# A change to a kernel

A Trainium2 kernel in Tile for eight cores. Each change is traced through the code before it is run; then its result is given, and at the end why.

## The inputs

From the reference program:

~~~python
D_MODEL = 1024
BATCH = 1
SEQ = 512
DEPTH = 1
CHUNK = 64
Q_BLOCK = 128
MEM_LEN = 256
HEAD_DIM = 64
BR_W = 512
N_BRANCH = 4
A_HEADS = BR_W // (2 * HEAD_DIM)
F_HEADS = BR_W // HEAD_DIM
CONV_W = BR_W
CONV_K = 31
SC_W = BR_W
SC_K = 3
IN_COLS = 3 * BR_W + (3 * BR_W + F_HEADS) + 2 * CONV_W + 3 * SC_W
X_HEADS = 4
X_HEAD_DIM = 128
X_W = X_HEADS * X_HEAD_DIM
D_FF = 2816
FFN_K = 3
EPS = 1e-6
kernel_name = "hybrid_parallel_gated_streaming_encoder"
_drawn_inputs = setup_float32
def setup_float32(seed: int = 0) -> dict:
    key = jax.random.key(0)
    ks = iter(jax.random.split(key, 48))
    L, D = DEPTH, D_MODEL
    def nrm(shape, scale):
        return jax.random.normal(next(ks), shape, jnp.float32) * scale
    def gain(shape):
        return 1.0 + nrm(shape, 0.05)
    return {
        "x": nrm((BATCH, SEQ, D), 1.0),
        "mem": nrm((BATCH, MEM_LEN, D), 1.0),
        "norm_mix_pre": gain((L, D)),
        "norm_mix_post": gain((L, D)),
        "w_in": nrm((L, D, IN_COLS), D ** -0.5),
        "b_fgt": 2.0 + nrm((L, F_HEADS), 0.1),
        "lam_q1": nrm((L, HEAD_DIM), 0.1),
        "lam_k1": nrm((L, HEAD_DIM), 0.1),
        "lam_q2": nrm((L, HEAD_DIM), 0.1),
        "lam_k2": nrm((L, HEAD_DIM), 0.1),
        "diff_norm": gain((L, 2 * HEAD_DIM)),
        "b_glu": nrm((L, 2 * CONV_W), 0.02),
        "conv_dw": nrm((L, CONV_K, CONV_W), CONV_K ** -0.5),
        "conv_dw_b": nrm((L, CONV_W), 0.02),
        "conv_ln_g": gain((L, CONV_W)),
        "conv_ln_b": nrm((L, CONV_W), 0.02),
        "sc_w": nrm((L, SC_K, SC_W), SC_K ** -0.5),
        "w_branch": nrm((L, N_BRANCH, BR_W, D), BR_W ** -0.5),
        "w_gate": nrm((L, D, N_BRANCH * D), D ** -0.5),
        "b_gate": nrm((L, N_BRANCH * D), 0.02),
        "w_out": nrm((L, D, D), D ** -0.5),
        "norm_x_pre": gain((L, D)),
        "norm_x_post": gain((L, D)),
        "norm_mem": gain((L, D)),
        "w_xq": nrm((L, D, X_W), D ** -0.5),
        "w_xkv": nrm((L, D, 2 * X_W), D ** -0.5),
        "w_xo": nrm((L, X_W, D), X_W ** -0.5),
        "norm_ffn_pre": gain((L, D)),
        "norm_ffn_post": gain((L, D)),
        "w_up": nrm((L, D, 2 * D_FF), D ** -0.5),
        "ffn_dw": nrm((L, FFN_K, 2 * D_FF), FFN_K ** -0.5),
        "ffn_dw_b": nrm((L, 2 * D_FF), 0.02),
        "w_down": nrm((L, D_FF, D), D_FF ** -0.5),
    }
def setup_float32(seed=0):
    import zlib
    import numpy as np
    out = dict(_drawn_inputs(seed))
    spreads = {}
    factors = {'b_fgt': 40.664,
     'lam_q1': 200.0,
     'lam_k2': 200.0,
     'b_glu': 7.569,
     'conv_dw_b': 4.499,
     'conv_ln_g': 2.99,
     'conv_ln_b': 8.0,
     'b_gate': 8.0,
     'ffn_dw_b': 4.171,
     'diff_norm': 3.879,
     'lam_k1': 8.0}
    for name, (base, spread) in spreads.items():
        noise = np.random.default_rng([zlib.crc32(name.encode()), seed]).standard_normal(out[name].shape)
        drawn = base * np.exp(spread * noise) if base else spread * noise
        out[name] = __import__('jax').numpy.asarray(drawn.astype(out[name].dtype))
    for name, factor in factors.items():
        out[name] = (out[name] * factor).astype(out[name].dtype)
    return out
def setup_inputs():
    return {k: jnp.asarray(v).astype(jnp.bfloat16) for k, v in setup_float32(0).items()}
~~~

## The kernel

This version passes the check below. Parts that the changes do not touch are left out, as marked.

~~~python
from concourse import mybir
import concourse.bass as bass
BF = mybir.dt.bfloat16
F32 = mybir.dt.float32
A = mybir.AluOpType
ACTF = mybir.ActivationFunctionType
AX = mybir.AxisListType
G = [list(range(8))]
EPS = 1e-6
SH = ("core_a", "core_b", "hbm")
def input_shard_spec():
    return {
# ... lines 13 to 21 left out
def kernel(tc, ins, outs):
    nc = tc.nc
    V, S, P, T, SY = nc.vector, nc.scalar, nc.gpsimd, nc.tensor, nc.sync
    out = outs[0]
    x, mem = ins["x"][0], ins["mem"][0]
    w_in, w_gate, w_up = ins["w_in"][0], ins["w_gate"][0], ins["w_up"][0]
# ... lines 28 to 33 left out
    def after(i, j):
        tc.add_manual_dep(i.ins, j.ins.name, dep_sync, reason="pace")
    def order(i, j):
        tc.add_manual_dep(i.ins, j.ins.name, dep_order, reason="order")
# ... lines 38 to 47 left out
                return i
            return call
    V, S, T = Pinned(nc.vector), Pinned(nc.scalar), Pinned(nc.tensor)
    from contextlib import ExitStack
    with ExitStack() as es:
        C = es.enter_context(tc.sbuf_pool(name="c", bufs=1))
# ... lines 54 to 61 stand in the diff
            return PM.tile(list(shape), dt, tag="mm", name="mm")
        def sc_(shape=(128, 512), dt=F32):
            return PA.tile(list(shape), dt, tag="sc", name="sc")
        def tp(shape=(128, 1024), dt=BF):
            return PT.tile(list(shape), dt, tag="tp", name="tp")
        def sm(shape=(128, 512), dt=F32):
            return PS.tile(list(shape), dt, tag="sm", name="sm")
        warm = C.tile([128, 512], BF, name="warm")
        V.memset(warm[:], 0.0)
        ident = C.tile([128, 128], BF, name="ident")
        P.memset(ident[:], 1.0)
        P.affine_select(out=ident[:], in_=ident[:], pattern=[[-1, 128]], compare_op=A.is_equal, fill=0.0, base=0, channel_multiplier=1)
        epsc = C.tile([128, 1], F32, name="epsc")
        V.memset(epsc[:], EPS)
        prow = C.tile([64, 128], BF, name="prow")
        V.memset(prow[:], 0.0)
# ... lines 78 to 80 left out
        csall = K.tile([128, 8, 2, 256], BF, name="csall")
# ... lines 82 to 87 left out
        cc = es.enter_context(tc.collective(
            replica_groups=G, sems=10,
            shared_outs=[stall[:], csall[:], afall[:], xkvall[:], mixT[:], hfall[:], rsb[:], finall[:]]))
        def send(sem, dst, src, acq, **kw):
            inc = cc.remote_dma_broadcast_einops(dst, src, remote_sem=cc.sems[sem], **kw)
            t = cc.last_trigger
# ... lines 94 to 99 stand in the diff
        w_in_r = w_in.rearrange("(k p) c -> p k c", p=128)
        base = (spid // 4) * 1536 + (spid % 4) * 128
        def load_qkv(i):
            SY.dma_start(out=wqkv[:, :, i * 128:(i + 1) * 128], in_=w_in_r[:, :, bass.ds(base + i * 512, 128)])
        load_qkv(2)
        SY.dma_start(out=wqkv[:, :, 384:386], in_=w_in_r[:, :, bass.ds((spid % 4) * 2 + 3072, 2)])
# ... lines 106 to 108 left out
        SY.dma_start(out=bft[:], in_=ins["b_fgt"][:, bass.ds((spid % 4) * 2, 2)].to_broadcast([128, 2]))
        crow = C.tile([48, 64], BF, name="crow")
        SY.dma_start(out=crow[32:34, :], in_=ins["b_glu"][0].rearrange("(u c) -> u c", u=2)[:, bass.ds(spid * 64, 64)])
        wcs = W.tile([128, 8, 5, 64], BF, name="wcs")
        def load_cs(i):
            SY.dma_start(out=wcs[:, :, i, :], in_=w_in_r[:, :, bass.ds(spid * 64 + (3080 + i * 512), 64)])
        load_cs(0)
        load_cs(1)
        SY.dma_start(out=prow[32:36, :], in_=ins["b_gate"][0].rearrange("(n c) -> n c", n=4)[:, bass.ds(spid * 128, 128)])
        for i in range(2, 5):
            load_cs(i)
        wg = W.tile([128, 8, 4, 128], BF, name="wg", tag="w2")
        wg_r = w_gate.rearrange("(k p) c -> p k c", p=128)
        pace = []
        for n in range(4):
            pace.append(SY.dma_start(out=wg[:, :, n, :], in_=wg_r[:, :, bass.ds(spid * 128 + n * 1024, 128)]))
# ... lines 125 to 127 left out
        pace.append(SY.dma_start(out=wxkv[:], in_=ins["w_xkv"][0].rearrange("(k p) c -> p k c", p=128)))
        wbr = ins["w_branch"][0]
# ... lines 130 to 135 left out
        bup = ins["ffn_dw"][0]
        bub = ins["ffn_dw_b"][0]
        for gv in range(2):
            for kt in range(3):
                w = 128 if kt < 2 else 96
                SY.dma_start(out=prow2[gv * 9 + kt * 3: gv * 9 + kt * 3 + 3, 0:w],
# ... lines 142 to 149 stand in the diff
        P.affine_select(out=mask2[:, 1, :], in_=mask2[:, 1, :], pattern=[[-1, 128]], compare_op=A.is_ge, fill=-1e30, base=0, channel_multiplier=1)
        vm2 = C.tile([128, 2, 2, 128], BF, name="vm2")
        P.memset(vm2[:], 1.0)
        P.memset(vm2[:, 1, 0, 64:128], 0.0)
        P.memset(vm2[:, 1, 1, 0:64], 0.0)
        ftab = C.tile([128, 2], F32, name="ftab")
        P.memset(ftab[:, 0:1], 0.0)
        P.memset(ftab[:, 1:2], 1.0)
        tri = C.tile([128, 512], F16, name="tri")
        P.memset(tri[:], 1.0)
        P.affine_select(out=tri[:, 0:128], in_=tri[:, 0:128], pattern=[[1, 128]], compare_op=A.is_ge, fill=0.0, base=0, channel_multiplier=-1)
        mhalf = C.tile([128, 4], F32, name="mhalf")
        P.memset(mhalf[:], -0.5)
        onef = C.tile([1, 128], F32, name="onef")
        P.memset(onef[:], 1.0)
        ones1k = C.tile([128, 128], F32, name="ones1k")
        P.memset(ones1k[:], 1.0 / 1024)
        P.dma_start(out=crow[0:31, :], in_=ins["conv_dw"][0])
        P.dma_start(out=crow[31:32, :], in_=ins["conv_dw_b"][:])
        P.dma_start(out=crow[34:35, :], in_=ins["conv_ln_g"][:])
        P.dma_start(out=crow[35:36, :], in_=ins["conv_ln_b"][:])
        P.dma_start(out=crow[36:39, :], in_=ins["sc_w"][0])
        lamt = C.tile([1, 4, 64], BF, name="lamt")
        for i, n in enumerate(("lam_q1", "lam_k1", "lam_q2", "lam_k2")):
            P.dma_start(out=lamt[:, i, :], in_=ins[n][:])
        P.dma_start(out=prow[36:37, :], in_=ins["diff_norm"][:])
        P.dma_start(out=prow[8:16, :], in_=ins["norm_mem"][0].rearrange("(k p) -> k p", p=128))
        P.dma_start(out=prow[16:24, :], in_=ins["norm_x_pre"][0].rearrange("(k p) -> k p", p=128))
        P.dma_start(out=prow[24:32, :], in_=ins["norm_ffn_pre"][0].rearrange("(k p) -> k p", p=128))
        identf = C.tile([128, 128], F32, name="identf")
        V.tensor_copy(identf[:], ident[:])
        pairs = C.tile([128, 64], F32, name="pairs")
        V.tensor_tensor(pairs[:], identf[:, 0:64], identf[:, 64:128], A.add)
        pair = C.tile([128, 2, 64], F32, name="pair")
        V.tensor_scalar(pair[:], pairs[:].unsqueeze(1).to_broadcast([128, 2, 64]), 1.0 / 1024, None, A.mult)
        s16 = C.tile([128, 16], F32, name="s16")
        V.tensor_reduce(s16[:], identf[:].rearrange("p (r j) -> p j r", j=16), AX.X, A.add)
# ... lines 187 to 190 left out
        pw = mm()
# ... lines 192 to 195 left out
        hT = W.tile([128, 8, 512], BF, name="hT", tag="w4")
        xn = K.tile([128, 4, 1024], BF, name="xn", tag="b1")
# ... lines 198 to 202 left out
        gmix = C.tile([128, 8], F32, name="gmix")
        def rstd(dst, src, **kw):
            S.activation(dst, src, ACTF.Ln, bias=epsc[:], **kw)
            return S.activation(dst, dst, ACTF.Exp, scale=-0.5)
        def tt(t):
            return slice(t * 128, (t + 1) * 128)
        def square(t):
            sqj = R.tile([128, 1024], BF, name="sqj", tag="st%d" % (t % 2))
            if t % 2 == 0:
                S.activation(sqj[:], xs[:, t, :], ACTF.Square, accum_out=ss[:, t:t + 1])
            else:
                V.tensor_tensor_reduce(sqj[:], xs[:, t, :], xs[:, t, :], 1.0, 0.0, A.mult, A.add, ss[:, t:t + 1])
        def scale(t):
            rstd(rs[:, t:t + 1], ss[:, t:t + 1], scale=1.0 / 1024)
        def xnorm(t):
# ... lines 218 to 236 stand in the diff
            V.tensor_copy(fg[:, 2 * b:2 * b + 2, :], pvs[b][:, :, 128:130])
        def vevict(b):
            V.tensor_tensor(v0[:, 2 * b:2 * b + 2, :], pvs[b][:, :, 0:128], vm[:, 0:1, :].to_broadcast([128, 2, 128]), A.mult)
            V.tensor_tensor(v1[:, 2 * b:2 * b + 2, :], pvs[b][:, :, 0:128], vm[:, 1:2, :].to_broadcast([128, 2, 128]), A.mult)
        pqk = [sc_(), sc_()]
        def qk(i, t0, t1):
            cols = slice(t0 * 128, t1 * 128)
            for k in range(8):
                T.matmul(pqk[i][:, cols], lhsT=wqkv[:, k, i * 128:(i + 1) * 128], rhs=hT[:, k, cols], start=(k == 0), stop=(k == 7),
                         skip_group_check=True)
        square(0)
        square(1)
        scale(0)
# ... lines 250 to 293 stand in the diff
        V.scalar_tensor_tensor(fa[:], f1[:], -1.0, f1[:], A.mult, A.max)
        fe = C.tile([128, 4, 2], F32, name="fe")
        S.activation(fe[:], fa[:], ACTF.Exp, scale=-1.0)
        fl = C.tile([128, 4, 2], F32, name="fl")
        lnop = S.activation(fl[:], fe[:], ACTF.Ln, bias=1.0)
        V.tensor_scalar(f1[:], f1[:], 0.0, None, A.min)
# ... lines 300 to 333 stand in the diff
            for c in range(2):
# ... lines 335 to 342 stand in the diff
                V.tensor_tensor_reduce(st[:, 0:L], sct[i][c][:, 0:L], cb[:, c, 0:L], -0.125, 3e38, A.add, A.min, nmx[:, c:c + 1])
                S.activation(pe[:, c, 0:L], st[:, 0:L], ACTF.Exp, bias=nmx[:, c:c + 1], scale=-1.0, accum_out=rsum[:, c:c + 1])
        ptst = {}
        def a_turn(i):
            for c in range(2):
                ptp = tp([128, 4, 128])
                for j in range(i + 1):
                    T.transpose(ptp[:, j, :], pet[i][:, c, j * 128:(j + 1) * 128], ident[:])
                ptst[i, c] = pts = R.tile([128, 4, 128], BF, name="pts%d" % c)
                if c == 0:
                    V.tensor_copy(pts[:, 0:i + 1, :], ptp[:, 0:i + 1, :])
                else:
                    S.copy(pts[:, 0:i + 1, :], ptp[:, 0:i + 1, :])
        def a_values(i):
            avt[i] = av = sm([128, 2, 128])
            for c in range(2):
                vv = (v0, v1)[c]
                for j in range(i + 1):
                    T.matmul(av[:, c, :], lhsT=ptst[i, c][:, j, :], rhs=vv[:, j, :], start=(j == 0), stop=(j == i))
        def a_norm(i):
# ... lines 363 to 429 stand in the diff
        P.memset(u2[64:128, 0:29], 0.0)
        P.memset(u2[64:128, 541:542], 0.0)
        V.scalar_tensor_tensor(u2[0:64, 30:286], psg[0:64, 0, :], ccol[0:64, 32:33], glu[0:64, :], A.add, A.mult)
# ... lines 433 to 514 stand in the diff
        var = C.tile([128, 4], F32, name="var")
        V.tensor_tensor(var[:], stt[:, 0], stt[:, 0], A.mult)
        V.tensor_tensor(var[:], stt[:, 1], var[:], A.subtract)
        V.tensor_scalar(var[:], var[:], 0.0, EPS, A.max, A.add)
# ... lines 519 to 527 stand in the diff
        pyn = tp([128, 2, 128])
        for b in range(4):
            h = b // 2
            T.transpose(pyn[h * 64:(h + 1) * 64, b % 2, :], yn[:, b, :], ident[:], tile_position=(0, h * 64))
        dd = K.tile([128, 256], BF, name="dd")
        V.tensor_scalar(dd[:], pyn[:].rearrange("p a t -> p (a t)"), chalf[:, 34:35], chalf[:, 35:36], A.mult, A.add)
        tc_ = K.tile([128, 256], BF, name="tc_")
        ctanh = S.activation(tc_[:], dd[:], ACTF.Tanh)
# ... lines 536 to 543 stand in the diff
        for k in range(4):
            pace.append(SY.dma_start(out=wo[:, 2 * k:2 * k + 2, :], in_=wo_r[:, 2 * k:2 * k + 2, :]))
        xo_ = K.tile([128, 512], BF, name="xo_")
        for h in range(2):
            SY.dma_start(out=xo_[h * 64:(h + 1) * 64, :], in_=x[bass.ds(spid * 64, 64), h * 512:(h + 1) * 512])
        gb = {}
        for n in ("norm_mix_post", "norm_x_post", "norm_ffn_post"):
            gb[n] = C.tile([128, 512], BF, name="g_" + n)
            for h in range(2):
                SY.dma_start(out=gb[n][h * 64:(h + 1) * 64, :], in_=ins[n][:, h * 512:(h + 1) * 512].to_broadcast([64, 512]))
        wxq = W.tile([128, 8, 512], BF, name="wxq", tag="w2")
        wxq_r = ins["w_xq"][0].rearrange("(k p) c -> p k c", p=128)
# ... lines 556 to 558 left out
        wxo_r = ins["w_xo"][0].rearrange("(k p) c -> p k c", p=128)
# ... lines 560 to 563 left out
        for gv in range(2):
            for k in range(2):
                pace.append(SY.dma_start(out=wu[:, 4 * k:4 * k + 4, gv, :], in_=wu_r[:, 4 * k:4 * k + 4, bass.ds(spid * 352 + gv * 2816, 352)]))
        wd = W.tile([128, 3, 1024], BF, name="wd", tag="w1")
        wdn = ins["w_down"][0]
        pace.append(SY.dma_start(out=wd[:, 0:2, :], in_=wdn[0:256].rearrange("(k p) c -> p k c", p=128)))
        pace.append(SY.dma_start(out=wd[0:96, 2, :], in_=wdn[256:352]))
        for a, b in zip(pace, pace[2:]):
            after(b, a)
        S.activation(C.tile([128, 1], F32, name="dln")[:], epsc[:], ACTF.Ln)
        mix = K.tile([128, 512], BF, name="mix")
        prods = [R.tile([128, 512], BF, name="prc%d" % n, tag=t) for n, t in enumerate(("pe", "pe", "pts0", "pts0"))]
        def br_cs(n):
            ps = mm()
            for k in range(8):
                T.matmul(ps[:], lhsT=wbcs[n * 64:(n + 1) * 64, k, :], rhs=csall[n * 64:(n + 1) * 64, k].rearrange("p h t -> p (h t)"),
                         start=(k == 0), stop=(k == 7))
            V.tensor_tensor(prods[2 + n][:], gate[:, 2 + n, :], ps[:], A.mult)
        def br_af(n):
            ps = sc_()
            for k in range(4):
                T.matmul(ps[:], lhsT=wb[:, n, k, :], rhs=afall[:, n * 4 + k, :], start=(k == 0), stop=(k == 3))
            V.tensor_tensor(prods[n][:], gate[:, n, :], ps[:], A.mult)
        br_cs(1)
        br_af(0)
        V.tensor_tensor(prods[3][:], prods[3][:], prods[0][:], A.add)
        br_af(1)
        V.tensor_tensor(prods[3][:], prods[3][:], prods[1][:], A.add)
        br_cs(0)
        V.tensor_tensor(mix[:], prods[3][:], prods[2][:], A.add)
        t_mix = send(5, mixT[:], mix[:], mixT[:], rearrange="R p (S t) -> S p R t")
        mss = C.tile([128, 2], F32, name="mss")
        mT = K.tile([128, 8, 256], BF, name="mT")
        for t in range(2):
            sqj = R.tile([128, 1024], BF, name="sqj", tag="st%d" % (t % 2))
            S.activation(sqj[:], ms[:, t, :], ACTF.Square, accum_out=mss[:, t:t + 1])
            V.tensor_scalar(mss[:, t:t + 1], mss[:, t:t + 1], 1.0 / 1024, EPS, A.mult, A.add)
            P.tensor_tensor(mss[:, t:t + 1], mss[:, t:t + 1], mhalf[:, 0:1], A.pow)
            V.tensor_scalar(ms[:, t, :], ms[:, t, :], mss[:, t:t + 1], None, A.mult)
            pt = tp([128, 8, 128])
            for k in range(8):
                T.transpose(pt[:, k, :], ms[:, t, k * 128:(k + 1) * 128], ident[:])
            V.tensor_tensor(mT[:, :, t * 128:(t + 1) * 128], pt[:], pcol[:, 8:16].unsqueeze(2).to_broadcast([128, 8, 128]), A.mult)
        px = sm([128, 256])
# ... lines 608 to 610 left out
        S.copy(xkvm[:], px[:])
        send(4, xkvall[:], xkvm[:], xkvall[:], repeat="R p f -> S p R f")
        xv = K.tile([128, 2, 512], BF, name="xv")
        for mb in range(2):
            pt = tp([128, 4, 128])
            for h in range(4):
                T.transpose(pt[:, h, :], xkvall[:, 4 + h, mb * 128:(mb + 1) * 128], ident[:])
# ... lines 618 to 634 left out
        def post_norm(py, g, res, nm, full=True):
# ... lines 636 to 643 left out
            V.scalar_tensor_tensor(xf[:], yg[:], r1[:], res[:], A.mult, A.add)
            return xb, xf
        def gain_T(xb, c0, nm):
            pt = tp([128, 4, 2, 64])
            for j in range(4):
                T.transpose(pt[:, j].rearrange("p h t -> p (h t)"), xb[:, j * 128:(j + 1) * 128], ident[:])
            xT = K.tile([128, 2, 4, 64], BF, name="xT" + nm)
            V.tensor_tensor(xT[:].rearrange("p h j t -> p j h t"), pt[:],
                            pcol[:, c0:c0 + 8].rearrange("p (h j) -> p j h", h=2).unsqueeze(3).to_broadcast([128, 4, 2, 64]), A.mult)
            return xT
        py = mm()
        for k in range(8):
            for h in range(2):
                T.matmul(py[h * 64:(h + 1) * 64, :], lhsT=mixT[:, k, :], rhs=wo[:, k, h * 512:(h + 1) * 512],
                         start=(k == 0), stop=(k == 7), tile_position=(0, h * 64))
# ... lines 659 to 661 left out
        pq = mm([128, 4, 64])
# ... lines 663 to 667 left out
        psx2 = mm([128, 2, 256])
        for hp in range(2):
            for e in range(2):
                T.matmul(psx2[e * 64:(e + 1) * 64, hp, :], lhsT=xq[:, hp * 2 + e, :], rhs=xkvall[:, hp * 2 + e, :],
                         start=True, stop=True, tile_position=(0, e * 64))
        xnm = C.tile([128, 2], F32, name="xnm")
        V.tensor_reduce(xnm[:], psx2[:], AX.X, A.max, negate=True)
# ... lines 675 to 677 left out
        for hp in range(2):
            S.activation(xp[:, hp, :], psx2[:, hp, :], ACTF.Exp, bias=xnm[:, hp:hp + 1], scale=r2[:], accum_out=xsum[:, hp:hp + 1])
        V.reciprocal(xsum[:], xsum[:])
        ptx = tp([128, 2, 2, 128])
        for hp in range(2):
            V.tensor_scalar(xp[:, hp, :], xp[:, hp, :], xsum[:, hp:hp + 1], None, A.mult)
            for mb in range(2):
                T.transpose(ptx[:, hp, mb, :], xp[:, hp, mb * 128:(mb + 1) * 128], ident[:])
        xpT = K.tile([128, 2, 2, 128], BF, name="xpT")
        V.tensor_copy(xpT[:], ptx[:])
        pox = mm([128, 4, 64])
# ... lines 689 to 693 left out
        S.copy(oxT[:], pox[:])
        pxo = mm()
        for k in range(4):
            for h in range(2):
                T.matmul(pxo[h * 64:(h + 1) * 64, :], lhsT=oxT[:, k, :], rhs=wxo[:, k, h * 512:(h + 1) * 512],
                         start=(k == 0), stop=(k == 3), tile_position=(0, h * 64))
# ... lines 700 to 703 left out
        V.tensor_scalar(sd[:], pairs[:], s1[:], None, A.mult)
        prb = sm([128, 64])
# ... lines 706 to 709 left out
        V.tensor_tensor(hfn[:], hfT[:].rearrange("p h j t -> p (h j) t"), rb[:].unsqueeze(1).to_broadcast([128, 8, 64]), A.mult)
        send(6, hfall[:], hfn[:], hfall[:], repeat="R p k t -> S p k R t")
        junk = C.tile([128, 1], F32, name="junk")
        S.activation(junk[:], epsc[:], ACTF.Silu)
        act = K.tile([128, 3, 512], BF, name="act")
        for kt in range(3):
# ... lines 716 to 722 stand in the diff
                c0 = gv * 9 + kt * 3
                cbias = 18 + gv * 3 + kt
                z = R.tile([128, 514], BF, name="z%d" % gv, tag="st%d" % gv)
                u = R.tile([128, 512], BF, name="u%d" % gv, tag=("pe", "pts0")[gv])
                P.memset(z[:, 0:2], 0.0)
                S.copy(z[0:w, 2:514], ps[0:w, :])
                V.tensor_scalar(u[0:w, :], z[0:w, 2:514], fcol[0:w, c0 + 2:c0 + 3], fcol[0:w, cbias:cbias + 1], A.mult, A.add)
                V.scalar_tensor_tensor(u[0:w, :], z[0:w, 1:513], fcol[0:w, c0 + 1:c0 + 2], u[0:w, :], A.mult, A.add)
                V.scalar_tensor_tensor(u[0:w, :], z[0:w, 0:512], fcol[0:w, c0:c0 + 1], u[0:w, :], A.mult, A.add)
                uu.append(u)
            sg = R.tile([128, 512], BF, name="sg", tag="pts1")
            lastsilu = S.activation(sg[0:w, :], uu[0][0:w, :], ACTF.Silu)
            V.tensor_tensor(act[0:w, kt, :].rearrange("p (m s j) -> p s m j", s=8, m=4),
                            sg[0:w, :].rearrange("p (s m j) -> p s m j", s=8, m=4),
                            uu[1][0:w, :].rearrange("p (s m j) -> p s m j", s=8, m=4), A.mult)
        S.activation(junk[:], epsc[:], ACTF.Ln)
        dn = K.tile([128, 2, 4, 512], BF, name="dn", tag="b1")
# ... lines 740 to 746 stand in the diff
        for h in range(2):
            for m in range(4):
                T.matmul(pd[h, m][:], lhsT=act[0:96, 2, m * 128:(m + 1) * 128], rhs=wd[0:96, 2, h * 512:(h + 1) * 512], start=False, stop=True)
                if m % 2 == 0:
                    S.copy(dn[:, h, m, :], pd[h, m][:])
                else:
                    V.tensor_copy(dn[:, h, m, :], pd[h, m][:])
            send(7 + h, rsb[:, h], dn[:, h], rsb[:, h], rearrange="R (S j) m c -> S (R j) m c", sizes={"S": 8})
        pf = mm()
        for h in range(2):
            for m in range(4):
                T.matmul(pf[h * 64:(h + 1) * 64, :], lhsT=sel[:, m, :], rhs=rsb[:, h, m, :], start=(m == 0), stop=(m == 3),
                         tile_position=(0, h * 64))
        fin, _ = post_norm(pf, gb["norm_ffn_post"], x2, "e", full=False)
        send(9, finall[:], fin[:], finall[:], repeat="R p f -> S p R f")
        for h in range(2):
            SY.dma_start(out=out[0].rearrange("(r t) (h c) -> h t r c", r=8, h=2)[h], in_=finall[h * 64:(h + 1) * 64])
~~~

## The check

Each version is built for the chip and then run in the instruction-level simulator with its race detector on. The run must end, and the outputs must be finite and agree with the reference within bounds. A version can fail by a data race, a semaphore race, a deadlock, NaN or inf, wrong values, a read of memory that it has not written, or a refusal by the build. The simulator fills memory that was never written with NaN and refuses most reads of bytes that still belong to an earlier tile. Tile gives a tile its slot at its first write; tiles of one tag take their slots in the order in which the code first writes them, while other ready work may be reordered; a deadlock over slots is found when the kernel is built.

## Change 1, to the kernel above

~~~diff
--- before.py
+++ after.py
@@ -54,8 +54,8 @@
         W = es.enter_context(tc.sbuf_pool(name="w", bufs=1))
         K = es.enter_context(tc.sbuf_pool(name="k", bufs=1))
         R = es.enter_context(tc.sbuf_pool(name="r", bufs=2))
-        PM = es.enter_context(tc.psum_pool(name="pm", bufs=3))
-        PA = es.enter_context(tc.psum_pool(name="pa", bufs=2))
+        PM = es.enter_context(tc.psum_pool(name="pm", bufs=2))
+        PA = es.enter_context(tc.psum_pool(name="pa", bufs=3))
         PT = es.enter_context(tc.psum_pool(name="pt", bufs=2))
         PS = es.enter_context(tc.psum_pool(name="ps", bufs=1))
         def mm(shape=(128, 512), dt=F32):
@@ -94,6 +94,8 @@
             cc.wait_inc(cc.sems[sem], inc, acquire=[acq])
             return t
         xs = W.tile([128, 4, 1024], BF, name="xs", tag="w3")
+        prow1 = C.tile([8, 128], BF, name="prow1")
+        nc.scalar.dma_start(out=prow1[:], in_=ins["norm_mix_pre"][0].rearrange("(k p) -> k p", p=128))
         for t in range(4):
             SY.dma_start(out=xs[:, t, :], in_=x[t * 128:(t + 1) * 128, :])
         wqkv = W.tile([128, 8, 386], BF, name="wqkv", tag="w1")
@@ -142,8 +144,6 @@
                              in_=bup[:, bass.ds(spid * 352 + (gv * 2816 + kt * 128), w)])
                 SY.dma_start(out=prow2[18 + gv * 3 + kt: 19 + gv * 3 + kt, 0:w],
                              in_=bub.unsqueeze(0)[:, bass.ds(spid * 352 + (gv * 2816 + kt * 128), w)])
-        prow1 = C.tile([8, 128], BF, name="prow1")
-        P.dma_start(out=prow1[:], in_=ins["norm_mix_pre"][0].rearrange("(k p) -> k p", p=128))
         mask2 = C.tile([128, 2, 128], BF, name="mask2")
         P.memset(mask2[:], 0.0)
         P.memset(mask2[0:64, 0, 64:128], -1e30)
@@ -218,19 +218,19 @@
             V.tensor_scalar(xn[:, t, :], xs[:, t, :], rs[:, t:t + 1], None, A.mult)
         pts_ = {}
         def turn(t):
-            pts_[t] = pt = tp([128, 8, 128])
+            pts_[t] = ab = [tp([128, 5, 128]), mm([128, 3, 128], BF)]
             for k in range(8):
-                T.transpose(pt[:, k, :], xn[:, t, k * 128:(k + 1) * 128], ident[:])
+                T.transpose(ab[k // 5][:, k % 5, :], xn[:, t, k * 128:(k + 1) * 128], ident[:])
         def evict(t):
-            pt = pts_[t]
-            V.tensor_tensor(hT[:, 0:4, tt(t)], pt[:, 0:4, :], gmix[:, 0:4].unsqueeze(2).to_broadcast([128, 4, 128]), A.mult)
-            for k in range(4, 8):
-                S.activation(hT[:, k, tt(t)], pt[:, k, :], ACTF.Copy, scale=gmix[:, k:k + 1])
+            a, b = pts_[t]
+            V.tensor_tensor(hT[:, 0:5, tt(t)], a[:], gmix[:, 0:5].unsqueeze(2).to_broadcast([128, 5, 128]), A.mult)
+            for k in range(5, 8):
+                S.activation(hT[:, k, tt(t)], b[:, k - 5, :], ACTF.Copy, scale=gmix[:, k:k + 1])
         pvs = {}
         def vproj(t):
             bb = t % 2
             if bb == 0:
-                pvs[t // 2] = mm([128, 2, 130])
+                pvs[t // 2] = (sm, sc_)[t // 2]([128, 2, 130])
             for k in range(8):
                 T.matmul(pvs[t // 2][:, bb, :], lhsT=hT[:, k, tt(t)], rhs=wqkv[:, k, 256:386], start=(k == 0), stop=(k == 7))
         def fget(b):
@@ -250,44 +250,42 @@
         square(2)
         xnorm(0)
         turn(0)
-        pp1 = sm([128, 8], BF)
+        pp1 = mm([128, 8], BF)
         T.transpose(pp1[:, 0:8], prow1[:], ident[0:8, 0:8])
-        V.tensor_copy(gmix[:], pp1[:, 0:8])
         square(3)
         scale(1)
         scale(2)
+        V.tensor_copy(gmix[:], pp1[:, 0:8])
         xnorm(1)
         turn(1)
+        scale(3)
+        xnorm(2)
         evict(0)
-        xnorm(2)
-        scale(3)
+        turn(2)
+        xnorm(3)
         vproj(0)
-        turn(2)
         evict(1)
-        xnorm(3)
+        turn(3)
         vproj(1)
-        turn(3)
         evict(2)
         qk(0, 0, 2)
         vproj(2)
+        evict(3)
+        fget(0)
+        vproj(3)
+        qk(0, 2, 4)
+        fget(1)
         vgrp = vpid // 4
         mask = C.tile([128, 128], BF, name="mask")
         V.tensor_copy(mask[:].unsqueeze(1), mask2[:, bass.ds(vgrp, 1), :])
-        vm = C.tile([128, 2, 128], BF, name="vm")
-        V.tensor_copy(vm[:].unsqueeze(1), vm2[:, bass.ds(vgrp, 1), :, :])
         isF = C.tile([128, 1], F32, name="isF")
         V.tensor_copy(isF[:], ftab[:, bass.ds(vgrp, 1)])
         isA = C.tile([128, 1], F32, name="isA")
         V.tensor_scalar(isA[:], isF[:], -1.0, 1.0, A.mult, A.add)
         isF8 = C.tile([128, 1], F32, name="isF8")
         V.tensor_scalar(isF8[:], isF[:], -8.0, None, A.mult)
-        evict(3)
-        fget(0)
-        qk(0, 2, 3)
-        vproj(3)
-        fget(1)
-        qk(0, 3, 4)
-        qk(1, 0, 4)
+        expo = C.tile([128, 1], F32, name="expo")
+        V.tensor_scalar(expo[:], isA[:], -0.5, None, A.mult)
         f1 = C.tile([128, 4, 2], F32, name="f1")
         V.tensor_tensor(f1[:], fg[:], bft[:].unsqueeze(1).to_broadcast([128, 4, 2]), A.add)
         fa = C.tile([128, 4, 2], F32, name="fa")
@@ -300,34 +298,61 @@
         V.tensor_tensor(f1[:], f1[:], fl[:], A.subtract)
         fhl = C.tile([128, 4, 2], F16, name="fhl")
         V.tensor_scalar(fhl[:], f1[:], isF8[:], 60000.0, A.mult, A.min)
-        vevict(0)
+        vm = C.tile([128, 2, 128], BF, name="vm")
+        V.tensor_copy(vm[:].unsqueeze(1), vm2[:, bass.ds(vgrp, 1), :, :])
+        S.activation(C.tile([128, 1], F32, name="dtanh")[:], epsc[:], ACTF.Tanh)
+        qk(1, 0, 4)
         vevict(1)
         S.copy(qT[:], pqk[0][:])
         V.tensor_copy(kT[:], pqk[1][:])
+        vevict(0)
+        psg = mm([128, 2, 256])
+        def c_in(i):
+            for k in range(8):
+                for th in range(2):
+                    T.matmul(psg[th * 64:(th + 1) * 64, i, :], lhsT=wcs[:, k, i, :], rhs=hT[:, k, th * 256:(th + 1) * 256],
+                             start=(k == 0), stop=(k == 7), tile_position=(0, th * 64))
+        c_in(0)
+        ccp = mm([128, 128], BF)
+        T.transpose(ccp[0:64, 0:39], crow[0:39, :], ident[0:39, 0:39])
+        T.transpose(ccp[64:128, 0:39], crow[0:39, :], ident[0:39, 0:39], tile_position=(0, 64))
+        ccol = C.tile([128, 39], F32, name="ccol")
+        V.tensor_copy(ccol[:], ccp[:, 0:39])
+        chalf = C.tile([128, 39], F32, name="chalf")
+        V.tensor_scalar(chalf[:], ccol[:], 0.5, None, A.mult)
+        cw = C.tile([128, 16], BF, name="cw")
+        P.memset(cw[64:128, 15:16], 0.0)
+        V.tensor_copy(cw[0:64, :], chalf[0:64, 0:31:2])
+        V.tensor_copy(cw[64:128, 0:15], chalf[64:128, 1:30:2])
+        id2 = C.tile([128, 64], BF, name="id2")
+        V.tensor_copy(id2[:], pairs[:])
+        dw2 = C.tile([128, 16, 64], BF, name="dw2")
+        P.tensor_tensor(dw2[:], id2[:].unsqueeze(1).to_broadcast([128, 16, 64]), cw[:].unsqueeze(2).to_broadcast([128, 16, 64]), A.mult)
+        cbias = C.tile([128, 1], F32, name="cbias")
+        P.memset(cbias[64:128, :], 0.0)
+        V.tensor_copy(cbias[0:64, :], ccol[0:64, 31:32])
+        id2x = C.tile([128, 65], BF, name="id2x")
+        V.memset(id2x[:, 64:65], 1.0)
+        V.tensor_copy(id2x[:, 0:64], pairs[:])
         cb = K.tile([128, 2, 512], F32, name="cb")
-        pcb = [mm(), mm()]
+        pcb = [sc_(), sc_()]
         for h in range(2):
             ps = pcb[h]
             for b in range(4):
                 T.matmul(ps[:, b * 128:512], lhsT=fhl[:, b, h:h + 1].to_broadcast([128, 128]),
                          rhs=tri[:, 0:512 - b * 128], start=(b == 0), stop=(b == 3), skip_group_check=True)
-        lp = C.tile([1, 2, 64], F32, name="lp")
-        V.tensor_tensor(lp[:], lamt[:].rearrange("p (a b) c -> p a b c", b=2)[:, :, 0, :],
-                        lamt[:].rearrange("p (a b) c -> p a b c", b=2)[:, :, 1, :], A.mult)
-        lsum = C.tile([1, 2], F32, name="lsum")
-        V.tensor_reduce(lsum[:], lp[:], AX.X, A.add)
-        lex = C.tile([1, 2], F32, name="lex")
-        S.activation(lex[:], lsum[:], ACTF.Exp)
-        nlam = C.tile([1, 1], F32, name="nlam")
-        V.tensor_tensor(nlam[:], lex[:, 1:2], lex[:, 0:1], A.subtract)
-        V.tensor_scalar(nlam[:], nlam[:], -0.2, None, A.add)
         S.copy(cb[:, 0, :], pcb[0][:])
         V.tensor_copy(cb[:, 1, :], pcb[1][:])
         afT = K.tile([128, 512], BF, name="afT")
         sct, pet, rst, avt, ybt = {}, {}, {}, {}, {}
         def a_scores(i):
             L = 128 * (i + 1)
-            sct[i] = sc = [sc_(), sc_()]
+            if i == 0:
+                sct[8] = [sc_(), sc_()]
+            if i < 2:
+                sct[i] = sc = [t[:, i * 128:i * 128 + L] for t in sct[8]]
+            else:
+                sct[i] = sc = [sc_(), sc_()]
             for c in range(2):
                 T.matmul(sc[c][:, 0:L], lhsT=qT[c * 64:(c + 1) * 64, i * 128:(i + 1) * 128], rhs=kT[c * 64:(c + 1) * 64, 0:L],
                          start=True, stop=False, skip_group_check=True)
@@ -335,8 +360,8 @@
                 T.matmul(sc[c][:, L - 128:L], lhsT=ident[:], rhs=mask[:], start=False, stop=True, skip_group_check=True)
         def a_exp(i):
             L = 128 * (i + 1)
-            rst[i] = rsum = R.tile([128, 2], F32, name="rsum")
-            nmx = R.tile([128, 2], F32, name="nmx")
+            rst[i] = rsum = C.tile([128, 2], F32, name="rsum%d" % i)
+            nmx = C.tile([128, 2], F32, name="nmx%d" % i)
             pet[i] = pe = R.tile([128, 2, 512], BF, name="pe")
             for c in range(2):
                 st = R.tile([128, 512], F32, name="st%d" % c)
@@ -363,67 +388,29 @@
             rsum, av = rst[i], avt[i]
             V.reciprocal(rsum[:], rsum[:])
             V.tensor_tensor(rsum[:, 1:2], rsum[:, 1:2], coef[:], A.mult)
-            ya = R.tile([128, 128], F32, name="ya")
+            ya = C.tile([128, 128], F32, name="ya%d" % i)
             V.tensor_scalar(ya[:], av[:, 0, :], rsum[:, 0:1], None, A.mult)
             V.scalar_tensor_tensor(ya[:], av[:, 1, :], rsum[:, 1:2], ya[:], A.mult, A.add)
-            ysq = R.tile([128, 128], F32, name="ysq")
-            yss = R.tile([128, 1], F32, name="yss")
+            ysq = C.tile([128, 128], F32, name="ysq%d" % i)
+            yss = C.tile([128, 1], F32, name="yss%d" % i)
             V.tensor_tensor_reduce(ysq[:], ya[:], ya[:], 1.0 / 128, EPS, A.mult, A.add, yss[:])
-            P.tensor_tensor(yss[:], yss[:], mhalf[:, 0:1], A.pow)
+            P.tensor_tensor(yss[:], yss[:], expo[:], A.pow)
             return ya, yss
         def a_scale(i, ya, yss):
-            V.tensor_scalar(yss[:], yss[:], isA[:], isF[:], A.mult, A.add)
             ybt[i] = yb = R.tile([128, 128], BF, name="yb")
-            V.tensor_scalar(yb[:], ya[:], yss[:], None, A.mult)
+            S.activation(yb[:], ya[:], ACTF.Copy, scale=yss[:])
         def a_out(i):
             yt = tp([128, 128])
             T.transpose(yt[:], ybt[i][:], ident[:])
             S.activation(afT[:, i * 128:(i + 1) * 128], yt[:], ACTF.Copy, scale=geff[:])
         a_scores(0)
-        psg = mm([128, 2, 256])
-        for i in range(2):
-            for k in range(8):
-                for th in range(2):
-                    T.matmul(psg[th * 64:(th + 1) * 64, i, :], lhsT=wcs[:, k, i, :], rhs=hT[:, k, th * 256:(th + 1) * 256],
-                             start=(k == 0), stop=(k == 7), tile_position=(0, th * 64))
-        lps = sm([128, 1])
-        T.matmul(lps[:], lhsT=onef[:], rhs=nlam[:], start=True, stop=True)
-        coeft = C.tile([128, 2], F32, name="coeft")
-        V.memset(coeft[:], 1.0)
-        V.tensor_copy(coeft[:, 0:1], lps[:])
-        coef = C.tile([128, 1], F32, name="coef")
-        V.tensor_copy(coef[:], coeft[:, bass.ds(vgrp, 1)])
-        pp2 = sm([128, 128], BF)
-        T.transpose(pp2[:, 0:64], prow[:], ident[0:64, 0:64])
-        pcol = C.tile([128, 64], F32, name="pcol")
-        V.tensor_copy(pcol[:], pp2[:, 0:64])
-        bgh = C.tile([128, 4], F32, name="bgh")
-        V.tensor_scalar(bgh[:], pcol[:, 32:36], 0.5, None, A.mult)
-        geff = C.tile([128, 1], F32, name="geff")
-        V.tensor_scalar(geff[:], pcol[:, 36:37], 0.8, None, A.mult)
-        V.tensor_scalar(geff[:], geff[:], isA[:], isF[:], A.mult, A.add)
-        ccp = sm([128, 128], BF)
-        T.transpose(ccp[0:64, 0:39], crow[0:39, :], ident[0:39, 0:39])
-        T.transpose(ccp[64:128, 0:39], crow[0:39, :], ident[0:39, 0:39], tile_position=(0, 64))
-        ccol = C.tile([128, 39], F32, name="ccol")
-        V.tensor_copy(ccol[:], ccp[:, 0:39])
-        chalf = C.tile([128, 39], F32, name="chalf")
-        V.tensor_scalar(chalf[:], ccol[:], 0.5, None, A.mult)
-        cw = C.tile([128, 16], BF, name="cw")
-        P.memset(cw[64:128, 15:16], 0.0)
-        V.tensor_copy(cw[0:64, :], chalf[0:64, 0:31:2])
-        V.tensor_copy(cw[64:128, 0:15], chalf[64:128, 1:30:2])
-        id2 = C.tile([128, 64], BF, name="id2")
-        V.tensor_copy(id2[:], pairs[:])
-        dw2 = C.tile([128, 16, 64], BF, name="dw2")
-        P.tensor_tensor(dw2[:], id2[:].unsqueeze(1).to_broadcast([128, 16, 64]), cw[:].unsqueeze(2).to_broadcast([128, 16, 64]), A.mult)
-        cbias = C.tile([128, 1], F32, name="cbias")
-        P.memset(cbias[64:128, :], 0.0)
-        V.tensor_copy(cbias[0:64, :], ccol[0:64, 31:32])
+        a_scores(1)
+        c_in(1)
         a_exp(0)
+        a_exp(1)
         glu = K.tile([128, 256], BF, name="glu")
         gl = S.activation(glu[:], psg[:, 1, :], ACTF.Tanh, bias=chalf[:, 33:34], scale=0.5)
-        a_scores(1)
+        a_turn(0)
         V.tensor_scalar(glu[:], glu[:], 1.0, None, A.add)
         u2 = K.tile([128, 542], BF, name="u2")
         P.memset(u2[0:64, 0:30], 0.0)
@@ -433,82 +420,102 @@
         V.scalar_tensor_tensor(u2[64:128, 285:541], psg[64:128, 0, :], ccol[64:128, 32:33], glu[64:128, :], A.add, A.mult)
         V.tensor_copy(u2[64:128, 29:285], u2[0:64, 30:286])
         V.tensor_copy(u2[0:64, 286:542], u2[64:128, 285:541])
-        a_turn(0)
-        psx = mm([128, 2, 256])
-        psc = mm([128, 256])
+        a_scores(2)
+        pss = {}
         def s_in(i):
-            dst = {2: psx[:, 0, :], 3: psx[:, 1, :], 4: psc[:]}[i]
+            if i == 2:
+                pss[0] = mm([128, 2, 256])
+            if i == 4:
+                pss[1] = mm([128, 256])
+            dst = pss[1][:] if i == 4 else pss[0][:, i - 2, :]
             for k in range(8):
                 for th in range(2):
                     T.matmul(dst[th * 64:(th + 1) * 64, :], lhsT=wcs[:, k, i, :], rhs=hT[:, k, th * 256:(th + 1) * 256],
                              start=(k == 0), stop=(k == 7), tile_position=(0, th * 64))
         s_in(2)
-        a_exp(1)
+        a_exp(2)
         a_values(0)
+        a_turn(1)
         pc = mm()
-        for m in range(16):
-            a = m % 2
-            T.matmul(pc[a * 64:(a + 1) * 64, :], lhsT=dw2[:, m, :], rhs=u2[:, 2 * m:2 * m + 512],
-                     start=(m < 2), stop=(m >= 14), tile_position=(0, a * 64))
-        a_scores(2)
+        def c_dw(m0):
+            for m in range(m0, m0 + 8):
+                a = m % 2
+                T.matmul(pc[a * 64:(a + 1) * 64, :], lhsT=dw2[:, m, :], rhs=u2[:, 2 * m:2 * m + 512],
+                         start=(m < 2), stop=(m >= 14), tile_position=(0, a * 64))
+        c_dw(0)
+        lp = C.tile([1, 2, 64], F32, name="lp")
+        V.tensor_tensor(lp[:], lamt[:].rearrange("p (a b) c -> p a b c", b=2)[:, :, 0, :],
+                        lamt[:].rearrange("p (a b) c -> p a b c", b=2)[:, :, 1, :], A.mult)
+        lsum = C.tile([1, 2], F32, name="lsum")
+        V.tensor_reduce(lsum[:], lp[:], AX.X, A.add)
+        lex = C.tile([1, 2], F32, name="lex")
+        S.activation(lex[:], lsum[:], ACTF.Exp)
+        nlam = C.tile([1, 1], F32, name="nlam")
+        V.tensor_tensor(nlam[:], lex[:, 1:2], lex[:, 0:1], A.subtract)
+        V.tensor_scalar(nlam[:], nlam[:], -0.2, None, A.add)
+        lps = tp([128, 1], F32)
+        T.matmul(lps[:], lhsT=onef[:], rhs=nlam[:], start=True, stop=True)
+        coeft = C.tile([128, 2], F32, name="coeft")
+        V.memset(coeft[:], 1.0)
+        V.tensor_copy(coeft[:, 0:1], lps[:])
+        coef = C.tile([128, 1], F32, name="coef")
+        V.tensor_copy(coef[:], coeft[:, bass.ds(vgrp, 1)])
+        pp2 = tp([128, 128])
+        T.transpose(pp2[:, 0:64], prow[:], ident[0:64, 0:64])
+        pcol = C.tile([128, 64], F32, name="pcol")
+        V.tensor_copy(pcol[:], pp2[:, 0:64])
+        bgh = C.tile([128, 4], F32, name="bgh")
+        V.tensor_scalar(bgh[:], pcol[:, 32:36], 0.5, None, A.mult)
+        geff = C.tile([128, 1], F32, name="geff")
+        V.tensor_scalar(geff[:], pcol[:, 36:37], 0.8, None, A.mult)
+        V.tensor_scalar(geff[:], geff[:], isA[:], isF[:], A.mult, A.add)
         y0 = a_norm(0)
-        a_turn(1)
+        a_scores(3)
+        a_values(1)
+        a_scale(0, *y0)
+        a_out(0)
+        a_exp(3)
+        c_dw(8)
+        a_turn(2)
+        y1 = a_norm(1)
         ycT = K.tile([128, 512], BF, name="ycT")
         S.activation(ycT[:], pc[:], ACTF.Identity, bias=cbias[:])
-        a_exp(2)
-        a_scale(0, *y0)
-        a_out(0)
-        a_values(1)
         s_in(3)
-        a_scores(3)
-        y1 = a_norm(1)
-        a_turn(2)
-        pyc = mm([128, 4, 64])
+        pyc = tp([128, 4, 65], F32)
         for b in range(4):
-            T.matmul(pyc[:, b, :], lhsT=ycT[:, b * 128:(b + 1) * 128], rhs=id2[:], start=True, stop=True)
-        s_in(4)
+            T.matmul(pyc[:, b, :], lhsT=ycT[:, b * 128:(b + 1) * 128], rhs=id2x[:], start=True, stop=True)
         yv = K.tile([128, 4, 64], F32, name="yv")
-        V.tensor_copy(yv[:], pyc[:])
+        S.copy(yv[:], pyc[:, :, 0:64])
         ysqc = K.tile([128, 4, 64], F32, name="ysqc")
-        S.activation(ysqc[:], pyc[:], ACTF.Square)
+        S.activation(ysqc[:], pyc[:, :, 0:64], ACTF.Square)
         stm = C.tile([128, 2, 4], F32, name="stm")
-        V.tensor_reduce(stm[:, 0, :], yv[:], AX.X, A.add)
+        V.tensor_copy(stm[:, 0, :].unsqueeze(2), pyc[:, :, 64:65])
         V.tensor_reduce(stm[:, 1, :], ysqc[:], AX.X, A.add)
         send(0, stall[:], stm[:].rearrange("p a b -> p (a b)"), stall[:], repeat="R p f -> S p R f")
-        a_exp(3)
+        a_values(2)
         a_scale(1, *y1)
         a_out(1)
-        a_values(2)
+        a_turn(3)
+        y2 = a_norm(2)
+        s_in(4)
         sxb = K.tile([128, 2, 256], BF, name="sxb")
-        S.copy(sxb[:], psx[:])
+        S.copy(sxb[:], pss[0][:])
         gate = K.tile([128, 4, 512], BF, name="gate")
         pgs = {}
-        def g_mm(n):
-            pgs[n] = ps = mm()
-            for k in range(8):
-                T.matmul(ps[:], lhsT=wg[:, k, n, :], rhs=hT[:, k, :], start=(k == 0), stop=(k == 7))
+        def g_mm(n, h):
+            if h == 0:
+                pgs[n] = mm()
+            for k in range(h * 4, h * 4 + 4):
+                T.matmul(pgs[n][:], lhsT=wg[:, k, n, :], rhs=hT[:, k, :], start=(k == 0), stop=(k == 7))
         def g_ev(n):
             S.activation(gate[:, n, :], pgs[n][:], ACTF.Tanh, bias=bgh[:, n:n + 1], scale=0.5)
             V.tensor_scalar(gate[:, n, :], gate[:, n, :], 0.5, 0.5, A.mult, A.add)
-        g_mm(0)
-        y2 = a_norm(2)
-        a_turn(3)
-        g_ev(0)
+        a_values(3)
         a_scale(2, *y2)
         a_out(2)
-        w2 = K.tile([128, 258], BF, name="w2")
-        P.memset(w2[0:64, 0:2], 0.0)
-        V.tensor_tensor(w2[:, 2:258], psc[:], sxb[:, 0, :], A.mult)
-        V.tensor_copy(w2[64:128, 0:2], w2[0:64, 256:258])
-        yS = K.tile([128, 256], BF, name="yS")
-        V.tensor_scalar(yS[:], w2[:, 2:258], ccol[:, 38:39], None, A.mult)
-        V.scalar_tensor_tensor(yS[:], w2[:, 1:257], ccol[:, 37:38], yS[:], A.mult, A.add)
-        V.scalar_tensor_tensor(yS[:], w2[:, 0:256], ccol[:, 36:37], yS[:], A.mult, A.add)
-        V.tensor_tensor(yS[:], yS[:], sxb[:, 1, :], A.mult)
-        send(1, csall[64:128], yS[:], csall[64:128], repeat="R (h c) t -> S c R h t", sizes={"h": 2})
-        a_values(3)
-        g_mm(1)
+        g_mm(0, 0)
         y3 = a_norm(3)
+        g_mm(0, 1)
         stt = C.tile([128, 2, 4], F32, name="stt")
         V.tensor_reduce(stt[:].rearrange("p a b -> p (a b)"), stall[:].rearrange("p r s -> p s r"), AX.X, A.add)
         V.tensor_scalar(stt[:], stt[:], 1.0 / 512, None, A.mult)
@@ -519,9 +526,19 @@
         P.tensor_tensor(var[:], var[:], mhalf[:], A.pow)
         a_scale(3, *y3)
         a_out(3)
-        g_ev(1)
         send(2, afall[:], afT[:], afall[:], repeat="R p f -> S p R f")
-        g_mm(2)
+        g_ev(0)
+        w2 = K.tile([128, 258], BF, name="w2")
+        P.memset(w2[0:64, 0:2], 0.0)
+        V.tensor_tensor(w2[:, 2:258], pss[1][:], sxb[:, 0, :], A.mult)
+        V.tensor_copy(w2[64:128, 0:2], w2[0:64, 256:258])
+        yS = K.tile([128, 256], BF, name="yS")
+        V.tensor_scalar(yS[:], w2[:, 2:258], ccol[:, 38:39], None, A.mult)
+        V.scalar_tensor_tensor(yS[:], w2[:, 1:257], ccol[:, 37:38], yS[:], A.mult, A.add)
+        V.scalar_tensor_tensor(yS[:], w2[:, 0:256], ccol[:, 36:37], yS[:], A.mult, A.add)
+        V.tensor_tensor(yS[:], yS[:], sxb[:, 1, :], A.mult)
+        send(1, csall[64:128], yS[:], csall[64:128], repeat="R (h c) t -> S c R h t", sizes={"h": 2})
+        g_mm(1, 0)
         yn = K.tile([128, 4, 64], BF, name="yn")
         for b in range(4):
             V.tensor_scalar(yn[:, b, :], yv[:, b, :], stt[:, 0, b:b + 1], var[:, b:b + 1], A.subtract, A.mult)
@@ -536,8 +553,13 @@
         yC = K.tile([128, 256], BF, name="yC")
         V.scalar_tensor_tensor(yC[:], tc_[:], 1.0, dd[:], A.add, A.mult)
         send(3, csall[0:64], yC[:], csall[0:64], repeat="R (h c) t -> S c R h t", sizes={"h": 2})
-        g_mm(3)
+        g_mm(1, 1)
+        g_ev(1)
+        g_mm(2, 0)
+        g_mm(2, 1)
         g_ev(2)
+        g_mm(3, 0)
+        g_mm(3, 1)
         g_ev(3)
         wo = W.tile([128, 8, 1024], BF, name="wo")
         wo_r = ins["w_out"][0].rearrange("(k p) c -> p k c", p=128)
@@ -716,7 +738,7 @@
             w = 128 if kt < 2 else 96
             uu = []
             for gv in range(2):
-                ps = (mm, sc_)[gv]()
+                ps = (sc_, mm)[gv]()
                 for k in range(8):
                     T.matmul(ps[0:w, :], lhsT=wu[:, k, gv, kt * 128:kt * 128 + w], rhs=hfall[:, k].rearrange("p r t -> p (r t)"),
                              start=(k == 0), stop=(k == 7))
@@ -740,7 +762,7 @@
         def tpf():
             return tp((128, 512), F32)
         pd = {}
-        for (h, m), f in zip([(h, m) for h in range(2) for m in range(4)], (tpf, tpf, sm, mm, sc_, mm, sc_, mm)):
+        for (h, m), f in zip([(h, m) for h in range(2) for m in range(4)], (tpf, tpf, sm, sc_, mm, sc_, mm, sc_)):
             pd[h, m] = f()
             for kt in range(2):
                 T.matmul(pd[h, m][:], lhsT=act[:, kt, m * 128:(m + 1) * 128], rhs=wd[:, kt, h * 512:(h + 1) * 512], start=(kt == 0), stop=False)
~~~

### Trace

1. The hunks in order.
 - Pools: PM (tag mm) goes from 3 to 2 slots, PA (sc) from 2 to 3. PT 2 and PS 1 stay, for 8 banks.
 - `prow1` moves up, and its load moves from the gpsimd queue to the scalar queue.
 - `turn`/`evict`: the 8 transposes split 5 into a tp tile and 3 into an mm tile. `pvs` moves to sm and sc. `pp1` moves to mm.
 - The order of turns, evictions, projections and constants changes. `expo`, `dtanh` and `id2x` are new. `psg` and `ccp` come earlier, in mm. `pcb` moves to sc.
 - `a_scores` 0 and 1 share two sc tiles. Small attention tiles move to C with a name per i. The power takes `expo`, and `a_scale` runs on ScalarE.
 - `pss`, `c_dw`, `lps`, `pp2`, `pyc` and `g_mm` are reordered, and sends 1 and 2 swap. The FFN picks `(sc_, mm)`, and the `pd` list changes.

2. `prow1`: the `nc.scalar.dma_start` copies bf16 to bf16 without a transpose. The Trainium skill's DMA page allows a plain copy from the ACT queue. It is written whole, 8 by 128, before `T.transpose(pp1[:, 0:8], prow1[:], ...)`, and Tile tracks that dependency.

3. `turn`: k=0 goes to `ab[0][:,0]`, k=4 to `ab[0][:,4]`, k=5 to `ab[1][:,0]`, k=7 to `ab[1][:,2]`. The tiles take 1280 and 768 bytes, one bank each. `evict` reads a for 0..4 and `b[:, k - 5, :]` for 5..7, with the matching `gmix` columns. Values agree.

4. Is a cycle possible over mm's two slots at the start? After `pw` come turn 0's b, `pp1`, turn 1's b, turn 2's b, turn 3's b. Turn 1's b takes the slot of `pp1`, freed by `V.tensor_copy(gmix[:], pp1[:, 0:8])`, which stands before `xnorm(1)`. `evict(0)` precedes `turn(2)`, and `evict(1)` precedes `turn(3)`. The tp halves free at the same points. No cycle; the use of `pw` on lines 192 to 195 is not shown.

5. sc and sm at the projections: first writes in sc are `pqk[0]` (`qk(0, 0, 2)`), `pvs[1]` (`vproj(2)`), `pqk[1]`: three tiles, three slots. sm holds `pvs[0]` until `vevict(0)`, and its next tile is `av` of `a_values(0)`, later. `fget(0)`, `fget(1)` and both `vevict` calls read after their `vproj`. `vm` is written before `vevict(1)`. `pcb` takes sc slots freed by `qT`, `kT` and `vevict(1)`, all earlier in the code.

6. Shared score tiles: `a_scores(0)` writes columns 0:128, and `a_scores(1)` writes 128:384 through `t[:, 128:384]`, within 512. Does the second `start=True` spoil the first group? It clears the written bits of the bank, but the data stays by the Trainium skill's PSUM page. Group 0 has already received its mask matmul and gets no further addition. `T` is wrapped in `Pinned`, whose body is left out; matmuls complete in the order issued. Within `a_scores(1)` each c has its own bank, so its mask matmul still finds the bits set. `a_exp(0)` reads after both, and `sct[i][c][:, 0:L]` slices a view. Both tiles free after `a_exp(1)`, before `a_scores(2)`. `a_scores(3)` needs two of three slots, and `a_exp(2)` is earlier. That holds.

7. mm in the middle: `psg` takes one slot, `ccp` the other. `ccp` frees at `V.tensor_copy(ccol[:], ccp[:, 0:39])`. `pss[0]` takes that slot at `s_in(2)`. `pc` needs the slot of `psg`, whose last readers are the two `scalar_tensor_tensor` writes of `u2`, which precede `c_dw(0)` and which `c_dw` needs anyway. `pss[1]` at `s_in(4)` waits for `pc`, freed by the `ycT` activation, earlier. `pgs[0]` waits for `S.copy(sxb[:], pss[0][:])`, earlier than `g_mm(0, 0)`. `pgs[1]` follows `g_ev(0)`, and `pgs[2]` has the slot freed by the `w2` product. No stage needs three mm slots.

8. TensorE order against VectorE and ScalarE: `lps` waits for `nlam`, which needs `lex` on ScalarE, with only `a_turn(1)` copies ahead of it. `a_values(1)` waits for sm from `a_norm(0)`, which needs `coef`, hence `lps`, earlier on TensorE. `a_out(0)` needs `yb`, from `a_scale(0, *y0)`, after `a_norm(0)`. `a_values(2)` follows `a_norm(1)`, and `a_values(3)` follows `a_norm(2)`. tp's two slots pass through `lps`, `pp2`, `yt`, turn 2, `pyc`, `yt`, turn 3; each earlier one is read out by a line ahead of the next need. For pe, `a_exp(2)` follows `a_turn(0)` and `a_exp(3)` follows `a_turn(1)`; pts of turn 2 follow `a_values(0)`. Closed.

9. `c_dw`: m=0,1 start, m=14,15 stop, a alternates column halves of 64 partitions, so quadrants differ. Between the two calls TensorE writes other banks only. Bits survive and the sums are right.

10. `pyc`: 4*65*4 = 1040 bytes, one bank. `id2x[:, 0:64]` comes from `pairs` and column 64 is 1.0, so column 64 of `pyc` is the sum over 128 partitions of `ycT`, which equals the sum over 64 channels of both halves. Each b starts and stops in one matmul on separate columns. `stm[:, 0, :].unsqueeze(2)` is 4 by 1, like `pyc[:, :, 64:65]`. ScalarE and VectorE both read this bank, and Tile orders same-bank access.

11. `expo`: `isA*-0.5` gives -0.5 or -0.0. A power of zero yields 1 on a positive `yss` (the reduce starts from EPS), matching `isA*p + isF`. The operand on GpSimd is in SBUF. `Copy` with a pointer scale is already the form used in `evict`. `geff`, `pcol`, `coef` and `bgh` are written before `a_out(0)`, `a_norm(0)` and `g_ev(0)`; `chalf` before `glu`.

12. Sends: each keeps its own semaphore index and destination, and every core issues 0, 2, 1, 3. The wait at `stt` depends on send 0, issued earlier.

13. Tail: `pd` uses tp 2, sm 1, sc 3, mm 2: exactly eight. FFN tiles in `(sc_, mm)` are evacuated by `S.copy(z...)` each trip. `py`, `pq`, `psx2`, `pox`, `pxo` come in sequence with at most two needed. Lines 618 to 643 are left out.

14. SBUF: `ya` and `ysq` go from 2 to 4 slots of 512 bytes, +2048, and the rest adds a few hundred bytes. The total cannot be formed with tiles unseen.

15. Weighing: no certain fault appears. The riskiest new access is the two score groups in one bank, closed by `a_scores(1)` being issued after the stop of group 0 and before `a_exp(0)`. Residual risks are the SBUF total and mm tiles in unseen lines. The forecast is a pass.

Verdict before the run: it passes the check (chance of passing: 82 in 100).

### Result

The version passed the check.

## Why change 1 passed

A near version deadlocked:

~~~text
concourse.bass_interp.DeadlockException: Deadlock detected!
Tile rsum_578 (needed by I-583, InstActivation from kernel.py::44) is waiting for a slot of tag 'rsum' (without tag= or offset=, a tile's tag is its name) of pool 'r' (bufs=2); all of that tag's slots are held by rsum_518, rsum_527.
Tile wxq_912 (needed by I-913, InstDMACopy from kernel.py::578) is waiting for a slot of tag 'w2' of pool 'w' (bufs=1); all of that tag's slots are held by wg_168.
If the tiles on a line above must be live at the same time, raise bufs= for their tag or give some of them another tag.
[cut]
~~~

From that version to this one:

~~~diff
--- before.py
+++ after.py
@@ -348,7 +348,8 @@
         def a_scores(i):
             L = 128 * (i + 1)
-            if L <= 256:
-                pair_ = sc_([128, 2, 256])
-                sct[i] = sc = [pair_[:, 0, :], pair_[:, 1, :]]
+            if i == 0:
+                sct[8] = [sc_(), sc_()]
+            if i < 2:
+                sct[i] = sc = [t[:, i * 128:i * 128 + L] for t in sct[8]]
             else:
                 sct[i] = sc = [sc_(), sc_()]
@@ -360,6 +361,6 @@
         def a_exp(i):
             L = 128 * (i + 1)
-            rst[i] = rsum = R.tile([128, 2], F32, name="rsum")
-            nmx = R.tile([128, 2], F32, name="nmx")
+            rst[i] = rsum = C.tile([128, 2], F32, name="rsum%d" % i)
+            nmx = C.tile([128, 2], F32, name="nmx%d" % i)
             pet[i] = pe = R.tile([128, 2, 512], BF, name="pe")
             for c in range(2):
@@ -388,9 +389,9 @@
             V.reciprocal(rsum[:], rsum[:])
             V.tensor_tensor(rsum[:, 1:2], rsum[:, 1:2], coef[:], A.mult)
-            ya = R.tile([128, 128], F32, name="ya")
+            ya = C.tile([128, 128], F32, name="ya%d" % i)
             V.tensor_scalar(ya[:], av[:, 0, :], rsum[:, 0:1], None, A.mult)
             V.scalar_tensor_tensor(ya[:], av[:, 1, :], rsum[:, 1:2], ya[:], A.mult, A.add)
-            ysq = R.tile([128, 128], F32, name="ysq")
-            yss = R.tile([128, 1], F32, name="yss")
+            ysq = C.tile([128, 128], F32, name="ysq%d" % i)
+            yss = C.tile([128, 1], F32, name="yss%d" % i)
             V.tensor_tensor_reduce(ysq[:], ya[:], ya[:], 1.0 / 128, EPS, A.mult, A.add, yss[:])
             P.tensor_tensor(yss[:], yss[:], expo[:], A.pow)
~~~

The easiest place to break was `a_exp(2)`, which now stands before `a_norm(0)`. Each `rsum` tile lives from its Exp `accum_out` until the last read in `a_norm`. With `a_exp(0)`, `a_exp(1)` and `a_exp(2)` all ahead of `a_norm(0)`, three must be live at once.

The near version drew them from `R` under one name. The message says so: `rsum_578`, needed by an InstActivation, waits while both slots of bufs=2 are held by `rsum_518` and `rsum_527`, likely those of i=0 and i=1. The likely cycle is on ScalarE: freeing a slot needs `a_norm(0)`, which reads `coef`, which needs `S.activation(lex[:], lsum[:], ACTF.Exp)`, written after the blocked Exp. That ScalarE keeps code order rests on `Pinned`, whose body is left out. The `wxq` line looks like a consequence: `wg` awaits its `g_mm` readers.

`rst[i] = rsum = C.tile([128, 2], F32, name="rsum%d" % i)` gives each i its own tag, so no `rsum` tile waits for a slot. The deciding slot rule comes from the message.

The score tiles are the second risk. In the near version both c shared `pair_`, so the second start would clear the first's written bits before its mask matmul (PSUM page; not run). Now each c has its own tile.

On a chip. No chip run of this version is shown, and a pass in the simulator leaves that open.

The trace in hindsight. The forecast was right, but no step checked the `rsum` lifetimes, where the near version deadlocked; step 6 did close the score-bank risk.

Step 8 is false in "with only a_turn(1) copies ahead of it": the two Exp activations of `a_exp(2)` also stand ahead of `lex` on ScalarE, and those are what the `rsum` slots could block. It listed pe and pts but not `rsum`, with three live tiles against the old two buffers.

The pass settles the doubts of steps 14 and 15 about SBUF space and unseen mm tiles for this build. Steps 4, 6, 13 and 14 rested partly on left-out lines. Step 13 is slightly off in "Lines 618 to 643 are left out": line 635, `def post_norm(py, g, res, nm, full=True):`, is printed.

To carry over. When a software pipeline runs one more producer ahead of the first consumer, count the live tiles of every small per-iteration tag against bufs, and, where an engine keeps code order (here through `Pinned`), follow what the consumer needs back to the engine the blocked producer would hold.
